# A change to a kernel

A Trainium2 kernel in Tile for eight cores. Each change is traced through the code before it is run; then its result is given, and at the end why.

## The inputs

From the reference program:

~~~python
D_MODEL = 2048
BATCH = 1
SEQ = 256
DEPTH = 2
GRID_W = 64
CTX_LEN = 256
N_MIXERS = 2
MIXER_MLA = 0
MIXER_FOURIER = 1
N_MLA_LAYERS = (DEPTH + 1) // 2
N_FNO_LAYERS = DEPTH // 2
N_HEADS = 16
Q_LORA = 512
KV_LORA = 512
QK_NOPE = 128
QK_ROPE = 64
V_DIM = 128
ROPE_BASE = 10000.0
Q_BLOCK = 128
SM_SCALE = (QK_NOPE + QK_ROPE) ** -0.5
FNO_GROUPS = 8
FNO_GROUP_DIM = D_MODEL // FNO_GROUPS
D_FF = 5632
CONV_W = 3
NORM_EPS = 1e-6
N_MOD = 6
kernel_name = "hybrid_mla_fnet_convffn_dit"
_drawn_inputs = setup_float32
def setup_float32(seed: int = 0) -> dict:
    key = jax.random.key(0)
    ks = jax.random.split(key, 20)
    nrm = jax.random.normal
    f32 = jnp.float32
    D = D_MODEL
    return {
        "x": nrm(ks[0], (BATCH, SEQ, D), f32),
        "c": nrm(ks[1], (BATCH, D), f32),
        "ctx": nrm(ks[2], (BATCH, CTX_LEN, D), f32),
        "c_ctx": nrm(ks[3], (D,), f32),
        "ada_w": nrm(ks[4], (DEPTH, D, N_MOD * D), f32) * D ** -0.5,
        "ada_b": nrm(ks[5], (DEPTH, N_MOD * D), f32) * 0.02,
        "norm1_g": 1.0 + 0.02 * nrm(ks[6], (DEPTH, D), f32),
        "norm2_g": 1.0 + 0.02 * nrm(ks[7], (DEPTH, D), f32),
        "mla_w_dqkv": nrm(ks[8], (N_MLA_LAYERS, D, Q_LORA + KV_LORA + QK_ROPE), f32) * D ** -0.5,
        "mla_q_norm_g": 1.0 + 0.02 * nrm(ks[9], (N_MLA_LAYERS, Q_LORA), f32),
        "mla_kv_norm_g": 1.0 + 0.02 * nrm(ks[10], (N_MLA_LAYERS, KV_LORA), f32),
        "mla_w_uq": nrm(ks[11], (N_MLA_LAYERS, Q_LORA, N_HEADS * (QK_NOPE + QK_ROPE)), f32) * Q_LORA ** -0.5,
        "mla_w_ukv": nrm(ks[12], (N_MLA_LAYERS, KV_LORA, N_HEADS * (QK_NOPE + V_DIM)), f32) * KV_LORA ** -0.5,
        "mla_w_o": nrm(ks[13], (N_MLA_LAYERS, N_HEADS * V_DIM, D), f32) * (N_HEADS * V_DIM) ** -0.5,
        "fno_w": nrm(ks[14], (N_FNO_LAYERS, D, D), f32) * D ** -0.5,
        "ffn_w_up": nrm(ks[15], (DEPTH, D, 2 * D_FF), f32) * D ** -0.5,
        "ffn_conv_w": nrm(ks[16], (DEPTH, CONV_W, 2 * D_FF), f32) * CONV_W ** -0.5,
        "ffn_conv_b": nrm(ks[17], (DEPTH, 2 * D_FF), f32) * 0.02,
        "ffn_w_down": nrm(ks[18], (DEPTH, D_FF, D), f32) * D_FF ** -0.5,
        "final_norm_g": 1.0 + 0.02 * nrm(ks[19], (D,), f32),
    }
def setup_float32(seed=0):
    import zlib
    import numpy as np
    out = dict(_drawn_inputs(seed))
    spreads = {}
    factors = {'norm1_g': 6.941,
     'norm2_g': 2.841,
     'mla_q_norm_g': 8.0,
     'mla_kv_norm_g': 8.0,
     'ffn_conv_b': 3.589,
     'final_norm_g': 2.922}
    for name, (base, spread) in spreads.items():
        noise = np.random.default_rng([zlib.crc32(name.encode()), seed]).standard_normal(out[name].shape)
        drawn = base * np.exp(spread * noise) if base else spread * noise
        out[name] = __import__('jax').numpy.asarray(drawn.astype(out[name].dtype))
    for name, factor in factors.items():
        out[name] = (out[name] * factor).astype(out[name].dtype)
    return out
def setup_inputs():
    return {k: jnp.asarray(v).astype(jnp.bfloat16) for k, v in setup_float32(0).items()}
~~~

## The kernel

This version passes the check below. Parts that the changes do not touch are left out, as marked.

~~~python
import numpy as np
import ml_dtypes
import concourse.bass as bass
import concourse.tile as tile
from concourse import mybir
BF = mybir.dt.bfloat16
F32 = mybir.dt.float32
F16 = mybir.dt.float16
ALU = mybir.AluOpType
ACTF = mybir.ActivationFunctionType
AX = mybir.AxisListType
DEP = mybir.DependencyInfo(mybir.DependencyClass.Sync, mybir.DependencyReason.DATA)
G8 = [list(range(8))]
A8 = ("core_a", "core_b", "hbm")
D = 2048
EPS = 1e-6
DFF = 5632
FF = DFF // 8
SM = 192 ** -0.5
CAP = 1100000
def input_shard_spec():
    return {
# ... lines 23 to 34 left out
def _tables():
# ... lines 36 to 54 left out
    C, S = np.cos(th) / 16.0, np.sin(th) / 16.0
# ... lines 56 to 60 left out
class _K:
    def __init__(self, tc, ins, outs):
        self.tc, self.nc, self.ins, self.outs = tc, tc.nc, ins, outs
        self.loads = []
        self.q = []
        self.pending = None
        self.ncoll = 0
    def load(self, out, in_):
        self.q.append((out, in_))
    def mark(self, name):
        self.q.append(name)
    def gate(self, ins, name):
        self.pending = ins
        self.pump(name)
    def pump(self, name):
        while True:
            e = self.q.pop(0)
            if isinstance(e, str):
                assert e == name, (e, name)
                return
            i = self.issue(*e)
            if self.pending is not None:
                self.tc.add_manual_dep(i.ins, self.pending.ins.name, DEP, reason="gate")
                self.pending = None
    def issue(self, out, in_):
# ... lines 86 to 90 left out
        for prev, m in reversed(self.loads):
            tot += m
            if tot > CAP:
                self.tc.add_manual_dep(i.ins, prev.ins.name, DEP, reason="window")
# ... lines 95 to 97 left out
    def coll(self, outs, sems):
        self.ncoll += 1
        return self.tc.collective(replica_groups=G8, shared_outs=outs, sems=sems)
    def run(self):
# ... lines 102 to 108 left out
        with contextlib.ExitStack() as st:
            P = lambda name, bufs=1: st.enter_context(tc.sbuf_pool(name=name, bufs=bufs))
# ... lines 111 to 115 left out
            ET = mybir.EngineType
            with tc.manual_schedule(engines={ET.PE, ET.Activation, ET.DVE, ET.Pool, ET.SP}):
                self.body(early_d, trig_d, late_d)
    def mm(self, shape=(128, 512), dt=F32):
        return self.psp.tile(list(shape), dt, name="mm", tag="mm")
    def sm(self, shape, dt=F32):
        return self.psm.tile(list(shape), dt, name="smt", tag="smt", bufs=2)
    def warm(self, n):
        ps = self.sm([128, 256])
        for _ in range(int(2 * n)):
            self.nc.tensor.matmul(ps[:], self.fill[:, 0:128], self.fill[:], start=True, stop=True)
    def body(self, early_d, trig_d, late_d):
        tc, nc, ins = self.tc, self.nc, self.ins
        cp, wp, tp = self.cp, self.wp, self.tp
        V, A, T, PL = nc.vector, nc.scalar, nc.tensor, nc.gpsimd
        T_ = lambda shape, dt, name, tag=None: cp.tile(list(shape), dt, name=name, tag=tag or name)
# ... lines 132 to 155 left out
        pls = [wp.tile([128, 8, 192 + 64 * i], F16, name=f"pl{i}", tag=f"dnw{i}", bufs=1) for i in range(2)]
        rc1 = [wp.tile([128, 8, 192 + 64 * i], F16, name=f"rc1{i}", tag="dnw2" if i else "late", bufs=1) for i in range(2)]
        G = {}
        ada = {}
        def load_ada(l, m, halves=None, brk=None, at=2):
            if halves:
                hs_ = [wp.tile([128, 8, 256], BF, name="adah", tag=t, bufs=1) for t in halves]
                sl = lambda k: (hs_[k // 8], k % 8)
            else:
                w = wp.tile([128, 16, 256], BF, name="adaw", tag="adaw", bufs=3)
                sl = lambda k: (w, k)
            src = ins["ada_w"][l, :, m * 2048 : (m + 1) * 2048][:, bass.ds(pid * 256, 256)]
            src = src.rearrange("(k p) n -> p k n", p=128)
            for q in range(4):
                t, o = sl(q * 4)
                if q == at and brk:
                    self.mark(brk)
                self.load(t[:, o : o + 4, :], src[:, q * 4 : q * 4 + 4, :])
            ada[l, m] = lambda k, c: sl(k)[0][:, sl(k)[1], c * 128 : (c + 1) * 128]
        load_ada(0, 1)
        wdq = wp.tile([128, 2, 1152], BF, name="wdq", tag="wdq", bufs=1)
# ... lines 177 to 180 left out
        wuq = wp.tile([128, 4, 512], BF, name="wuq")
        usrc = ins["mla_w_uq"].rearrange("o (t p) n -> p (o t) n", p=128)
        self.load(wuq[:, :, 0:384], usrc)
        wukv = wp.tile([128, 4, 512], BF, name="wukv", tag="wukv", bufs=1)
# ... lines 185 to 194 left out
        def load_col(w, src):
            for q in range(4):
                self.load(w[:, q * 4 : q * 4 + 4, :], src[:, q * 4 : q * 4 + 4, :])
        load_ada(0, 2)
        wo = wp.tile([128, 16, 256], BF, name="wo", tag="wo", bufs=1)
# ... lines 200 to 204 left out
        dnt = wp.tile([128, 2048], BF, name="dnt")
        def load_up(l, g, marks={}):
            c0, n, vo = ((0, 256, 256), (256, 448, 512))[g]
            w = wp.tile([128, 16, vo + n], BF, name=f"up{g}", tag=f"up{g}", bufs=1)
            wv = w[:].rearrange("p (r t) n -> p t r n", t=2)
            m = (4, 2)[g]
            i = 0
            for t in range(2):
                for r0 in range(0, 8, m):
                    for h in range(2):
                        if i in marks:
                            self.mark(marks[i])
                        i += 1
                        src = ins["ffn_w_up"][l][:, h * DFF : (h + 1) * DFF][:, bass.ds(pid * FF + c0, n)]
                        src = src.rearrange("(r t p) n -> p t r n", t=2, p=128)[:, t, r0 : r0 + m, :]
                        self.load(wv[:, t, r0 : r0 + m, h * vo : h * vo + n], src)
            up[l, g] = w
        def load_dn(l):
            src = ins["ffn_w_down"][l]
            ws = []
            for jj in range(3):
                w = wp.tile([128, 2 if jj < 2 else 1, 2048], BF, name="dnw", tag=f"dnw{jj}", bufs=1)
                for q in range(2 if jj < 2 else 1):
                    j = jj * 2 + q
                    for c in range(2):
                        cs_ = slice(c * 1024, (c + 1) * 1024)
                        self.load(w[:, q, cs_], src[j * 128 : (j + 1) * 128, cs_])
                    ws.append(w[:, q, :])
            self.load(dnt[0:64, :], src[640:704, :])
            ws.append(dnt[:])
            dn[l] = ws
# ... lines 236 to 251 left out
        A.activation(dum[:, 1:2], dum[:, 2:3], ACTF.Exp)
        act = T_([128, 6, 256], BF, "act")
        V.tensor_copy(ssp[:, 0:4], sst[:])
        V.tensor_tensor(ssp[:, 4:8], sst[:], ssp[:, 0:4], ALU.subtract)
# ... lines 256 to 273 left out
        gps = {}
        def gemv_mm(l, m, both=False):
            w = ada[l, m]
            n = 2 if both else 1
            ps = self.sm([128, 2, 2])
            for t in range(2):
                for k in range(16):
                    T.matmul(ps[:, t, 0:n], w(k, t), cs[:, k, 0:n],
                             start=k == 0, stop=k == 15)
            gps[l, m] = ps
        def gemv_add(l, m, both=False, out=None):
            ps = gps[l, m]
            o = out if out is not None else T_([128, 2, 2], F32, f"mod{l}{m}")
            b = adabv[:, l, m, :]
            if both:
                V.tensor_tensor(o[:], ps[:], b.unsqueeze(2).broadcast_to([128, 2, 2]), ALU.add)
            else:
                V.tensor_tensor(o[:, :, 0], ps[:, :, 0], b, ALU.add)
            mods[l, m] = o
            return o
        def gemv(l, m, both=False, out=None):
            gemv_mm(l, m, both)
            return gemv_add(l, m, both, out)
        def gvec(l, m, g, name, both=False, k=float(D) ** 0.5):
            o = mods[l, m]
            r = T_([128, 2, 2], F32, name)
            gs = T_([128, 2], F32, name + "s")
            V.tensor_scalar(gs[:], g, k, None, ALU.mult)
            for t in range(2):
                n = 2 if both else 1
                V.tensor_scalar(r[:, t, 0:n], o[:, t, 0:n], 1.0, gs[:, t : t + 1], ALU.add, ALU.mult)
            return r
# ... lines 306 to 313 left out
        for q in range(4):
            for t in range(2):
                for k in range(4 * q, 4 * q + 4):
                    T.matmul(gps[0, 1][:, t, :], ada[0, 1](k, t), cs[:, k, :],
                             start=k == 0 and t == 0, stop=k == 15 and t == 1)
            if q < 3:
                self.warm((1, 1.5, 1.5)[q])
            if q == 2:
                vps = self.mm([128, 28], BF)
                T.transpose(vps[:], rows[:, :], ident[0:28, 0:28])
                V.tensor_copy(vec[:], vps[:])
        gemv_add(0, 1, both=True)
        G1 = gvec(0, 1, n1g(0), "G1", both=True, k=1.0 / 16)
        self.warm(3.5)
        hs = T_([128, 2, 512], F16, "hs")
        for t in range(2):
# ... lines 330 to 332 left out
        with self.coll([r[:] for r in rc1] + [bpr[:]], 3) as cc:
            def wkv(t, c0):
                return wdq[:, t, c0 : c0 + 128]
# ... lines 336 to 373 left out
                        V.scalar_tensor_tensor(rr[:, :, o : o + 2 - a], tv[:, :, a:2], 1.0 / 16, lv[:, :, a:2], ALU.mult, ALU.mult)
                    dgr = T_([128, 2, 8, 32], F32, "dgr", "pT1")
                    for s in range(2):
                        V.tensor_tensor(dgr[:, s, :, :], sel[:, s, :].unsqueeze(1).broadcast_to([128, 8, 32]),
                                        rr[:, s, :].unsqueeze(2).broadcast_to([128, 8, 32]), ALU.mult)
            def send1(i):
                incs.append(cc.remote_dma_broadcast_einops(rc1[i][:], pls[i][:], remote_sem=cc.sems[i],
                                                           rearrange="R p S f -> S p R f"))
            send1(0)
            xT = T_([128, 2, 256], BF, "xT")
            V.tensor_copy(xT[:], xps_[0][:])
            gemv_mm(0, 0, both=True)
            self.warm(5)
            shr = T_([128, 2, 2], F16, "shr")
            for v in range(2):
                V.tensor_tensor(shr[:, :, 1 - v], gps[0, 0][:, :, v], adabv[:, 0, 0, :], ALU.add)
            psB = self.sm([128, 14])
            for j in range(4):
                for t in range(2):
                    T.matmul(psB[:, 3 * j : 3 * j + 1], wdq[:, t, j * 128 : (j + 1) * 128], shr[:, t, 1:2],
                             start=t == 0, stop=t == 1)
            for j in range(5):
                c0 = 512 + j * 128
                o = 3 * j + 1 if j < 4 else 12
                for t in range(2):
                    T.matmul(psB[:, o : o + 2], wkv(t, c0), shr[:, t, :], start=t == 0, stop=t == 1)
            self.warm(1.5)
            bp = T_([128, 14], F16, "bp")
            last = V.tensor_copy(bp[:], psB[:])
            self.gate(last, 'c')
            incb = cc.remote_dma_broadcast_einops(bpr[:], bp[:], remote_sem=cc.sems[2], repeat="R p f -> S p R f")
            send1(1)
            inc0, inc = incs
            psRB = self.mm([128, 160])
            for s in range(2):
                T.matmul(psRB[:], ones32[:], dgr[:, s, 0:5, :], start=s == 0, stop=s == 1)
            rb1 = T_([128, 5, 32], F32, "rb1", "pT0")
            V.tensor_copy(rb1[:], psRB[:].rearrange("p (c i) -> p c i", i=32))
            psE = self.sm([96, 1])
            for s in range(2):
                T.matmul(psE[:], dgr[:, s, 5:8, :], ones32[:, 0:1], start=s == 0, stop=s == 1)
            epsr = T_([96, 1], F32, "epsr")
            V.tensor_copy(epsr[:], psE[:])
            qrz = {}
            for h in range(2):
                qrz[h] = T_([128, 256], F16, f"qrz{h}")
                PL.memset(qrz[h][:], 0.0)
            PL.memset(act[64:128, 5, :], 0.0)
            PL.tensor_copy(wuq[:, :, 384:512].rearrange("p j (h f) -> p j h f", h=2),
                           wuq[:, :, 0:384].rearrange("p j (h f) -> p j h f", h=2)[:, :, :, 128:192])
            cvr = T_([8, 1408], BF, "cvr", "S0")
            for (nm, r0, n) in (("ffn_conv_w", 0, 6), ("ffn_conv_b", 6, 2)):
                src = ins[nm]
                src = src.rearrange("l k (h f) -> (l k) h f", h=2) if n == 6 else src.rearrange("l (h f) -> l h f", h=2)
                PL.dma_start(out=cvr[r0 : r0 + n, 0:1280].rearrange("a (h f) -> a h f", h=2),
                             in_=src[:, :, bass.ds(gpid * FF, 640)])
                PL.dma_start(out=cvr[r0 : r0 + n, 1280:1408].rearrange("a (h f) -> a h f", h=2),
                             in_=src[:, :, bass.ds(gpid * FF + 640, 64)])
            cc.wait_inc(cc.sems[0], inc0, acquire=[rc1[0][:]])
            cc.wait_inc(cc.sems[2], incb, acquire=[bpr[:]])
            cc.wait_inc(cc.sems[1], inc, acquire=[rc1[1][:]])
        load_ada(0, 3)
        load_up(0, 0, {3: 'd'})
        load_up(0, 1, {1: 'e'})
        load_dn(0)
        load_ada(0, 5)
        load_ada(1, 1)
        load_ada(1, 0)
        late = wp.tile([128, 1536], BF, name="late", tag="late", bufs=1)
        self.load(late[:, 0:1024], late_d[:, :])
        fno = wp.tile([128, 16, 256], BF, name="fno", tag="wo", bufs=1)
        load_col(fno, ins["fno_w"].rearrange("o (t p) n -> p (o t) n", p=128))
        load_ada(1, 2, halves=("wdq", "wukv"))
        load_ada(1, 4, halves=("wuq", "adax"), brk='f', at=0)
        load_ada(1, 3, brk='g', at=0)
        load_up(1, 0, {0: 'h', 5: 'i'})
        load_up(1, 1)
        load_dn(1)
        load_ada(1, 5)
        self.mark('j')
        rc2 = T_([128, 8, 448], F16, "rc2", "B0")
        with self.coll([rc2[:]], 1) as cc:
            vps = self.sm([128, 14], BF)
            T.transpose(vps[:], rowsB[:, :], ident[0:14, 0:14])
            V.tensor_copy(vecB[:], vps[:])
            for g in range(3):
                base = 4 if g == 0 else 8
                V.tensor_copy(gg[:, :, g], vecB[:, base : base + 4])
            csq = T_([128, 384], BF, "csq")
            cg = T_([128, 12, 32], F16, "cg", "x2")
            m2 = T_([128, 448], F16, "m2")
            bs = T_([128, 14], F32, "bs")
            V.tensor_reduce(bs[:], bpr[:].rearrange("p r c -> p c r"), AX.X, ALU.add)
            brb = T_([128, 448], F16, "brb")
            V.tensor_tensor(brb[:, 0:384].rearrange("p (j g i) -> p j g i", j=4, g=3),
                            bs[:, 0:12].rearrange("p (j g) -> p j g", g=3).unsqueeze(3).broadcast_to([128, 4, 3, 32]),
                            rb1[:, 2:5, :].unsqueeze(1).broadcast_to([128, 4, 3, 32]), ALU.mult)
            V.tensor_tensor(brb[:, 384:448].rearrange("p (g i) -> p g i", g=2),
                            bs[:, 12:14].unsqueeze(2).broadcast_to([128, 2, 32]), rb1[:, 3:5, :], ALU.mult)
            psA = [self.mm([128, 192 + 64 * i]) for i in range(2)]
            for i in range(2):
                n = 192 + 64 * i
                for r in range(8):
                    T.matmul(psA[i][:], ident, rc1[i][:, r, :], start=r == 0, stop=False)
                T.matmul(psA[i][:], ident, brb[:, 192 * i : 192 * i + n], start=False, stop=True)
                A.activation(csq[:, i * 192 : (i + 1) * 192], psA[i][:, 0:192], ACTF.Square)
            psC = self.sm([96, 1])
            for j in range(4):
                T.matmul(psC[:], csq[:, j * 96 : (j + 1) * 96], ones[:, 0:1], start=j == 0, stop=j == 3)
            krx = T_([128, 32], F16, "krx")
            V.tensor_tensor(krx[:], psA[1][:, 224:256], rb1[:, 1, :], ALU.mult)
            r2l = T_([96, 1], F32, "r2l")
            r2 = T_([96, 1], F32, "r2")
            V.tensor_scalar(r2l[:], psC[:], 1.0 / 512, epsr[:], ALU.mult, ALU.add)
            PL.tensor_tensor(r2[:], r2l[:], mhalf[0:96, 0:1], ALU.pow)
            psK = self.sm([128, 32])
            T.matmul(psK[:], rotT, krx[:], start=True, stop=True)
            for i in range(2):
                V.tensor_tensor(cg[:, i * 6 : i * 6 + 6, :], psA[i][:, 0:192].rearrange("p (a i) -> p a i", i=32),
                                gg[:, i * 2 : i * 2 + 2, :].rearrange("p j g -> p (j g)").unsqueeze(2).broadcast_to([128, 6, 32]),
                                ALU.mult)
            dg2 = T_([96, 96], F32, "dg2")
            V.tensor_scalar(dg2[:], ident[0:96, 0:96], r2[:], None, ALU.mult)
            psR = self.mm([128, 96])
            T.matmul(psR[:], ones32[0:96, :], dg2[:], start=True, stop=True)
            V.tensor_tensor(m2[:, 384:416], psA[1][:, 192:224], rb1[:, 0, :], ALU.mult)
            t3 = T_([128, 2, 32], F32, "t3")
            V.tensor_tensor(t3[:, 0, :], krx[:], trig_o[:, 0, :], ALU.mult)
            V.tensor_tensor(t3[:, 1, :], psK[:], trig_o[:, 1, :], ALU.mult)
            V.tensor_tensor(m2[:, 416:448], t3[:, 0, :], t3[:, 1, :], ALU.add)
            last = V.tensor_tensor(m2[:, 0:384].rearrange("p (j f) -> p j f", j=4),
                            cg[:].rearrange("p (j g) i -> p j (g i)", g=3),
                            psR[:].unsqueeze(1).broadcast_to([128, 4, 96]), ALU.mult)
            self.gate(last, 'd')
            inc = cc.remote_dma_broadcast_einops(rc2[:], m2[:], remote_sem=cc.sems[0], repeat="R p f -> S p R f")
            PL.memset(dnt[64:128, :], 0.0)
            cc.wait_inc(cc.sems[0], inc, acquire=[rc2[:]])
        cvp_ = []
        def conv_mm():
            cvv = T_([128, 11, 8], F32, "cvv")
            cvp = self.sm([128, 11, 8], BF)
            for ct in range(11):
                o = 1280 if ct == 10 else (ct % 2) * 640 + (ct // 2) * 128
                T.transpose(cvp[:, ct, :], cvr[:, o : o + 128], ident[0:8, 0:8])
            cvp_.append((cvv, cvp))
        def conv_ev():
            cvv, cvp = cvp_[0]
            V.tensor_copy(cvv[:], cvp[:])
            self.cw = lambda l, k, ct: cvv[:, ct, l * 3 + k : l * 3 + k + 1]
            self.cb = lambda l, ct: cvv[:, ct, 6 + l : 7 + l]
            for l in range(2):
                csum[l] = T_([128, 11], F32, f"csum{l}")
                V.tensor_reduce(csum[l][:], cvv[:, :, l * 3 : l * 3 + 3], AX.X, ALU.add)
        csum = {}
        self.warm(9)
        ckvc = T_([128, 4, 8, 64], F16, "ckvc", "S1")
        for j in range(4):
# ... lines 531 to 539 left out
        def qproj(h):
            ps = self.mm([128, 256])
            for j in range(4):
                T.matmul(ps[:], wuq[:, j, h * 192 : h * 192 + 128], cq(j), start=j == 0, stop=j == 3)
            qn[h] = T_([128, 256], F16, f"qn{h}")
            return ps
        def kproj(h):
            ps = self.mm()
            for j in range(4):
                T.matmul(ps[:], wukv[:, j, h * 256 : h * 256 + 128], ckv(j), start=j == 0, stop=j == 3)
            kn[h] = T_([128, 512], F16, f"kn{h}")
            A.copy(kn[h][:], ps[:])
# ... lines 552 to 554 left out
        t1 = tp.tile([128, 256], F32, name="t1", tag="a0", bufs=3)
        t2 = tp.tile([128, 256], F32, name="t2", tag="a1", bufs=2)
# ... lines 557 to 573 left out
        def scores(b):
            h, qt = b
            ps = self.mm()
            qs = slice(qt * 128, (qt + 1) * 128)
            T.matmul(ps[:], qn[h][:, qs], kn[h][:], start=True, stop=False)
            T.matmul(ps[:], qrz[h][:, qs], rc2[:, :, 384:448], start=False, stop=True)
            pss[b] = ps
        def soft1(b):
            nm = tp.tile([128, 1], F32, name="nm", bufs=4)
            V.tensor_reduce(nm[:], pss[b][:], AX.X, ALU.max, negate=True)
            p = tp.tile([128, 512], BF, name="p", bufs=4)
            su = tp.tile([128, 1], F32, name="su", bufs=4)
            A.activation(p[:], pss[b][:], ACTF.Exp, bias=nm[:], accum_out=su[:])
            ps_[b], nms[b] = p, su
        def soft2(b):
            ri = tp.tile([128, 1], F32, name="ri", bufs=4)
            V.reciprocal(ri[:], nms[b][:])
            dgs[b] = tp.tile([128, 128], BF, name="dg", bufs=4)
            PL.tensor_scalar(dgs[b][:], ident, ri[:], None, ALU.mult)
        def soft3(b):
            pt = self.mm([128, 4, 128])
            for kt in range(4):
                T.matmul(pt[:, kt, :], ps_[b][:, kt * 128 : (kt + 1) * 128], dgs[b][:], start=True, stop=True)
            pts[b] = pt
        def soft4(b):
            h, qt = b
            qs = slice(qt * 128, (qt + 1) * 128)
            (A.copy if qt else V.tensor_copy)(pTs[h][:, :, qs], pts[b][:])
        def vproj(kp):
            ps = self.mm([128, 2, 256])
            for k2 in range(2):
                kt = kp * 2 + k2
                for j in range(4):
                    T.matmul(ps[:, k2, :], ckvc[:, j, 2 * kt : 2 * kt + 2, :], vr(j),
                             start=j == 0, stop=j == 3)
            return ps
        with self.coll([o[:] for o in oall], 2) as cc:
# ... lines 611 to 616 left out
            def pv(h):
                ops = self.mm([128, 256])
                for kt in range(4):
                    T.matmul(ops[:], vt[:, kt, h * 128 : (h + 1) * 128], pTs[h][:, kt, :], start=kt == 0, stop=kt == 3)
                last = (A.copy if h else V.tensor_copy)(om[h][:], ops[:])
                if h:
                    self.gate(last, 'e')
                return cc.remote_dma_broadcast_einops(oall[h][:], om[h][:], remote_sem=cc.sems[h],
                                                      repeat="R p f -> S p R f")
# ... lines 626 to 634 left out
            inc = pv(1)
            gemv_mm(0, 2)
            gemv_mm(0, 4)
            gemv_add(0, 2)
            gemv_add(0, 4)
            G2 = gvec(0, 4, n2g(0), "G2_0")
            self.warm(6.5)
            gemv(0, 3)
            for h in range(2):
                cc.wait_inc(cc.sems[h], inc, acquire=[oall[h][:]])
        A.activation(dum[:, 3:4], dum[:, 2:3], ACTF.Silu)
        def colproj(w, src, pp, done):
            for h in range(2):
                for t in range(2):
                    for r in range(8):
                        T.matmul(pp[t][:], w[:, 2 * r + h, t * 128 : (t + 1) * 128], src[h][:, r, :],
                                 start=h == 0 and r == 0, stop=h == 1 and r == 7)
                    if h:
                        done(t)
        cw_ = lambda *a: self.cw(*a)
        cb_ = lambda *a: self.cb(*a)
        def ssq_tok(sq):
            ps = self.sm([128, 2])
            for s in range(2):
                for t in range(2):
                    T.matmul(ps[:, s : s + 1], sq[:, t, s * 128 : (s + 1) * 128], ones[:, 0:1],
                             start=t == 0, stop=t == 1)
            return ps
        def rstd_tok(view, name):
            tot = T_([128, 2], F32, name + "t")
            V.tensor_reduce(tot[:], view.rearrange("p r s -> p s r"), AX.X, ALU.add)
            r = T_([128, 2], F32, name)
            tote = T_([128, 2], F32, name + "e")
            V.tensor_scalar(tote[:], tot[:], D * EPS, None, ALU.add)
            PL.tensor_tensor(r[:], tote[:], mhalf[:, 0:2], ALU.pow)
            return r
        def ffn(l, proj, g1, res, x, Gm, gate, out, gap1, gap2, gap3, post, late_gate=None, tail=None):
# ... lines 672 to 684 left out
            sq = tp.tile([128, 2, 256], BF, name="sqx", tag="sqx")
            with self.coll([r[:] for r in rcv] + [ssr_[:]], 3) as cc:
                pp = [self.mm([128, 256]) for _ in range(2)]
                incs = []
                def done(t):
                    V.scalar_tensor_tensor(pay[t][:, 0:256], pp[t][:], gG[:, t, :], rG[:, t, :], ALU.mult, ALU.add)
                    incs.append(cc.remote_dma_broadcast_einops(rcv[t][:], pay[t][:], remote_sem=cc.sems[t],
                                                               repeat="R p f -> S p R f"))
                    V.scalar_tensor_tensor(x[:, t, :], pp[t][:], g1[:, t, 0:1], res(t), ALU.mult, ALU.add)
                    A.activation(sq[:, t, :], x[:, t, :], ACTF.Square)
                proj(pp, done)
                inc = incs[0]
                self.warm(2)
                ps = ssq_tok(sq)
                self.gate(V.tensor_copy(ssy[:], ps[:]), 'fj'[l])
                inc2 = cc.remote_dma_broadcast_einops(ssr_[:], ssy[:], remote_sem=cc.sems[2], repeat="R p f -> S p R f")
                for t in range(2):
                    cc.wait_inc(cc.sems[t], inc, acquire=[rcv[t][:]])
                cc.wait_inc(cc.sems[2], inc2, acquire=[ssr_[:]])
            for f in gap1:
                f()
            if tail:
                for t in range(2):
                    V.tensor_scalar(xF[:, t, :], x[:, t, :], fg[:, t : t + 1], None, ALU.mult)
            rt = rstd_tok(ssr_[:], f"rf{l}")
            dgf = T_([128, 2, 128], F32, f"dgf{l}", "dgf")
            for s in range(2):
                V.tensor_scalar(dgf[:, s, :], ident, rt[:, s : s + 1], None, ALU.mult)
            sv, ups = {}, {}
            def up_mm(cts, t):
                cts = cts if isinstance(cts, (list, range)) else [cts]
                if t == 0:
                    for ct in cts:
                        ups[ct] = self.mm([128, 257])
                m = 2 if len(cts) > 1 else 8
                for r0 in range(0, 8, m):
                    for ct in cts:
                        g, o = (0, (ct % 2) * 256 + (ct // 2) * 128) if ct < 4 else (1, 384 if ct == 10 else (ct % 2) * 512 + (ct // 2 - 2) * 128)
                        for r in range(r0, r0 + m):
                            T.matmul(ups[ct][:], up[l, g][:, 2 * r + t, o : o + 128], rcv[t][:, r, 0:257],
                                     start=t == 0 and r == 0, stop=t == 1 and r == 7)
            for ct in range(4):
                up_mm(ct, 0)
            up_mm(0, 1)
            rps = self.sm([128, 256])
            T.matmul(rps[:], ones32[:], dgf[:].rearrange("p s f -> p (s f)"), start=True, stop=True)
            rb = T_([128, 256], F32, f"rb{l}", "kn1")
            A.copy(rb[:], rps[:])
            st, m0s = {}, {}
            def conv1(ct):
                ps = ups[ct]
                v = tp.tile([128, 258], F32, name="vt_", bufs=3)
                V.tensor_tensor(v[:, 1:257], ps[:, 0:256], rb[:], ALU.mult)
                V.tensor_scalar(v[:, 0:258:257], ps[:, 256:257].broadcast_to([128, 2]), -1.0, None, ALU.mult)
                bb = tp.tile([128, 1], F32, name="bb", bufs=4)
                V.scalar_tensor_tensor(bb[:], ps[:, 256:257], csum[l][:, ct : ct + 1], cb_(l, ct), ALU.mult, ALU.add)
                a0 = tp.tile([128, 256], F32, name="a0", tag="a0", bufs=3)
                A.activation(a0[:], v[:, 1:257], ACTF.Identity, scale=cw_(l, 1, ct), bias=bb[:])
                if ct < 8:
                    m0s[ct] = tp.tile([128, 256], F32, name="m0", bufs=2)
                    A.activation(m0s[ct][:], v[:, 0:256], ACTF.Copy, scale=cw_(l, 0, ct))
                st[ct] = (v, a0)
            def conv2(ct):
                v, a0 = st[ct]
                a1 = tp.tile([128, 256], F32, name="a1", tag="a1", bufs=2)
                if ct < 8:
                    PL.tensor_tensor(a1[:], a0[:], m0s[ct][:], ALU.add)
                else:
                    V.scalar_tensor_tensor(a1[:], v[:, 0:256], cw_(l, 0, ct), a0[:], ALU.mult, ALU.add)
                a2 = tp.tile([128, 256], BF, name="a2", bufs=5)
                V.scalar_tensor_tensor(a2[:], v[:, 2:258], cw_(l, 2, ct), a1[:], ALU.mult, ALU.add)
                sv[ct] = a2
                if ct == 10:
                    sg = tp.tile([64, 256], BF, name="sgt", bufs=1)
                    A.activation(sg[:], a2[64:128, :], ACTF.Silu)
                    sv["g"] = sg
                elif ct % 2:
                    sg = tp.tile([128, 256], BF, name="sg", bufs=2)
                    A.activation(sg[:], a2[:], ACTF.Silu)
                    sv["g"] = sg
            def conv3(ct):
                if ct == 10:
                    V.tensor_tensor(act[0:64, 5, :], sv[10][0:64, :], sv["g"][:], ALU.mult)
                elif ct % 2:
                    V.tensor_tensor(act[:, ct // 2, :], sv[ct - 1][:], sv["g"][:], ALU.mult)
            for ct in range(13):
                if ct == 7:
                    PL.tensor_copy(up[l, 1][:, :, 448:512], up[l, 1][:, :, 896:960])
                if ct < 11:
                    if ct == 4:
                        up_mm(range(4, 9), 0)
                        up_mm(9, 0)
                    if ct:
                        up_mm(ct, 1)
                    if ct == 9:
                        up_mm(10, 0)
                    conv1(ct)
                if 0 <= ct - 2 < 11:
                    conv3(ct - 2)
                if 0 <= ct - 1 < 11:
                    conv2(ct - 1)
            yp = T_([128, 8, 256], BF, f"yp{l}0", "S0")
            yr = T_([128, 8, 256], BF, f"yr{l}0", f"{'AB'[l]}0")
            yp1 = T_([128, 2, 8, 128], BF, f"yp{l}1", "S1")
            yr1 = T_([128, 2, 8, 128], BF, f"yr{l}1", f"{'AB'[l]}1")
            parts = [(yp[:], yr[:])] + [(yp1[:, u, :, :], yr1[:, u, :, :]) for u in range(2)]
            Wd = dn[l]
            sums = {}
            SL = ((0, slice(0, 256)), (1, slice(0, 128)), (1, slice(128, 256)))
            def ysum_mm(i, s=None):
                sl = SL[i][1]
                cs_ = slice(s * 128, s * 128 + 128) if s is not None else slice(0, sl.stop - sl.start)
                ps = self.mm([128, cs_.stop - cs_.start])
                for r in range(8):
                    T.matmul(ps[:], ident, parts[i][1][:, r, cs_], start=r == 0, stop=r == 7)
                sums[i, s] = (SL[i][0], cs_ if s is not None else sl, ps)
            def ysum_ev(i, s=None):
                t, sl, ps = sums[i, s]
                V.scalar_tensor_tensor(out[:, t, sl], ps[:], gate[:, t, 0:1], x[:, t, sl], ALU.mult, ALU.add)
                post(t, sl)
            def ysum(i, s=None):
                ysum_mm(i, s)
                ysum_ev(i, s)
            with self.coll([p[1] for p in parts] + (tail.outs if tail else []), 8 if tail else 3) as cc:
                dps, incs = {}, []
                def send(i):
                    incs.append(cc.remote_dma_broadcast_einops(parts[i][1], parts[i][0], remote_sem=cc.sems[i],
                                                               rearrange="R p S f -> S p R f"))
                def down_mm(t, s2, js):
                    if js[0] == 0:
                        dps[s2] = self.mm([128, 2, 256])
                    ps = dps[s2]
                    for q in range(2):
                        f0 = (s2 * 2 + q) * 256 + t * 128
                        for j in js:
                            T.matmul(ps[:, q, :], Wd[j][:, f0 : f0 + 128], act[:, j, :],
                                     start=j == 0 and q == 0, stop=j == 5 and q == 1)
                for s2 in range(4):
                    down_mm(0, s2, (0, 1, 2, 3))
                if l == 0:
                    PL.tensor_scalar(late[:, 1024:1536].rearrange("p (t n) -> p t n", t=2),
                                     late[:, 0:1024].rearrange("p (t n) -> p t n", t=2)[:, :, 256:512], -1.0, None, ALU.mult)
                if late_gate:
                    late_gate()
                for s2 in range(4):
                    down_mm(0, s2, (4, 5))
                    (V.tensor_copy if s2 % 2 else A.copy)(yp[:, s2 * 2 : s2 * 2 + 2, :], dps[s2][:])
                send(0)
                for u in range(2):
                    for i, (q0, n) in enumerate(((0, 4), (4, 2), (6, 2)) if u else ((0, 4), (4, 4))):
                        ps = self.mm([128, n, 128])
                        for q in range(n):
                            f0 = (q0 + q) * 256 + 128
                            for j in range(6):
                                T.matmul(ps[:, q, :], Wd[j][:, f0 : f0 + 128], act[:, j, u * 128 : (u + 1) * 128],
                                         start=j == 0, stop=j == 5)
                        last = (A.copy if i == 1 else V.tensor_copy)(yp1[:, u, q0 : q0 + n, :], ps[:])
                    send(1 + u)
                if l == 0:
                    self.gate(last, 'g')
                cc.wait_inc(cc.sems[0], incs[0], acquire=[parts[0][1]])
                if tail:
                    cc.wait_inc(cc.sems[1], incs[1], acquire=[parts[1][1]])
                    ysum_mm(0, 0)
                    ysum_ev(0, 0)
                    tail.xg(sums[0, 0])
                    ysum_mm(1)
                    ysum_ev(1)
                    tail.xg(sums[1, None])
                    ysum_mm(0, 1)
                    tail.ssq(cc, 0)
                    tail.send(cc, 0)
                    tail.xg(sums[0, 1])
                    ysum_ev(0, 1)
                    tail.send(cc, 1)
                    tail.rt(cc, 0)
                    cc.wait_inc(cc.sems[2], incs[2], acquire=[parts[2][1]])
                    ysum_mm(2)
                    ysum_ev(2)
                    tail.xg(sums[2, None])
                    tail.ssq(cc, 1)
                    tail.send(cc, 2)
                    tail.finish(cc)
                    return
                ysum(0)
                for f in gap2:
                    f()
                cc.wait_inc(cc.sems[1], incs[1], acquire=[parts[1][1]])
                ysum(1)
                for f in gap3:
                    f()
                cc.wait_inc(cc.sems[2], incs[2], acquire=[parts[2][1]])
            ysum(2)
        x1 = T_([128, 2, 256], F32, "x1")
        x2 = T_([128, 2, 256], F32, "x2")
        def mod1(m, g=None):
            def f():
                gemv(1, m)
                if g is not None:
                    G[m] = gvec(1, m, g, f"G{m}b")
            return f
        gemv5 = T_([128, 2, 2], F32, "mod05")
        hf = T_([128, 2, 256], BF, "hf", "dgf")
        shf = T_([128, 2], BF, "shf")
        sqf = tp.tile([128, 2, 256], BF, name="sqx", tag="sqx")
        def hf_ev(t):
            return V.tensor_scalar(hf[:, t, :], x2[:, t, :], G[1][:, t, 0:1], None, ALU.mult)
        def post0(t, sl):
            A.activation(sqf[:, t, sl], x2[:, t, sl], ACTF.Square)
        ffn(0, lambda *a: colproj(wo, oall, *a), mods[0, 2], lambda t: xT[:, t, :], x1, G2, gemv5, x2,
            [lambda: (conv_mm(), conv_ev())], [mod1(1, n1g(1)), lambda: hf_ev(0)], [], post0, lambda: gemv(0, 5, out=gemv5))
        sspay = T_([128, 2], BF, "sspay")
        ssr = T_([128, 8, 2], BF, "ssr")
        with self.coll([ssr[:]], 1) as cc:
            self.gate(hf_ev(1), 'h')
            ps = ssq_tok(sqf)
            V.tensor_copy(sspay[:], ps[:])
            inc = cc.remote_dma_broadcast_einops(ssr[:], sspay[:], remote_sem=cc.sems[0], repeat="R p f -> S p R f")
            cc.wait_inc(cc.sems[0], inc, acquire=[ssr[:]])
        csd = late[:, 0:1024].rearrange("p (t n) -> p t n", t=2)
        nsn = late[:, 1024:1536].rearrange("p (t n) -> p t n", t=2)
        dps = []
        for s in range(2):
            ps = self.mm()
            for t in range(2):
                T.matmul(ps[:], hf[:, t, s * 128 : (s + 1) * 128], csd[:, t, :], start=t == 0, stop=t == 1)
            dps.append(ps)
        gemv_mm(1, 0)
        self.warm(3.5)
        rtf = rstd_tok(ssr[:], "rtf")
        gemv_add(1, 0)
        V.tensor_scalar(shf[:], mods[1, 0][:, :, 0], 16.0, None, ALU.mult)
        tv2 = lambda ap, t: ap.rearrange("p (c n) -> p c n", c=2)[:, :, t * 128 : (t + 1) * 128]
        abt = [T_([128, 2, 2, 128], BF, f"ab{t}", ("hs", "xtok")[t]) for t in range(2)]
        for t in range(2):
            V.tensor_scalar(abt[t][:, 1, :, :], tv2(dps[1][:], t), rtf[:, 1:2], None, ALU.mult)
            A.activation(abt[t][:, 0, :, :], tv2(dps[0][:], t), ACTF.Copy, scale=rtf[:, 0:1])
        fm = [T_([128, 256], BF, f"fm{t}") for t in range(2)]
        fall = [T_([128, 8, 256], BF, f"fall{t}", f"B{t}") for t in range(2)]
        with self.coll([f[:] for f in fall], 2) as cc:
            for t in range(2):
                ps = self.mm([128, 256])
                for s in range(2):
                    T.matmul(ps[:], abt[t][:, s, 0, :], csd[:, s, 0:256], start=s == 0, stop=False)
                    T.matmul(ps[:], abt[t][:, s, 1, :], nsn[:, s, :],
                             start=False, stop=False)
                for k in range(2):
                    T.matmul(ps[:, 0:1], csd[:, k, t * 128 : (t + 1) * 128], shf[:, k : k + 1],
                             start=False, stop=k == 1)
                last = A.copy(fm[t][:], ps[:])
                if t:
                    self.gate(last, 'i')
                inc = cc.remote_dma_broadcast_einops(fall[t][:], fm[t][:], remote_sem=cc.sems[t],
                                                     repeat="R p f -> S p R f")
            for t in range(2):
                cc.wait_inc(cc.sems[t], inc, acquire=[fall[t][:]])
        gemv(1, 2)
        mod1(4, n2g(1))()
        gemv(1, 3)
        x3 = T_([128, 2, 256], F32, "x3", "x1")
        x4 = T_([128, 2, 256], F32, "x4", "x2")
        mod15 = T_([128, 2, 2], F32, "mod15")
        fg = T_([128, 2], F32, "fg")
        V.tensor_scalar(fg[:], vecB[:, 12:14], float(D) ** 0.5, None, ALU.mult)
        xg = T_([128, 2, 256], BF, "xg", "trig")
        sqe = tp.tile([128, 2, 256], BF, name="sqx", tag="sqx")
        gF = T_([128, 2], F32, "gF")
        xF = T_([128, 2, 256], F32, "xF", "pT1")
        def tail_prep():
            gemv(1, 5, out=mod15)
            V.tensor_tensor(gF[:], mod15[:, :, 0], fg[:], ALU.mult)
        def post1(t, sl):
            A.activation(sqe[:, t, sl], x4[:, t, sl], ACTF.Square)
        fsp = [T_([128, 2], BF, f"fsp{s}") for s in range(2)]
        fsr = [T_([128, 8, 2], BF, f"fsr{s}") for s in range(2)]
        fp = [T_([128, 256 if i == 0 else 128], BF, f"fpay{i}", ("om0", "om1", "fm0")[i]) for i in range(3)]
        fr = [wp.tile([128, 8, 256 if i == 0 else 128], BF, name=f"frcv{i}", tag=("wo", "late", "wuq")[i], bufs=1)
              for i in range(3)]
        od = self.outs[0].rearrange("o (s p) (r f) -> p (o s) r f", p=128, r=8)
        for s in range(2):
            V.memset(fsp[s][:], 0.0)
        fin, rts = {}, {}
        class Tail:
            outs = [f[:] for f in fsr] + [f[:] for f in fr]
            def xg(_, e):
                t, sl, ps = e
                V.scalar_tensor_tensor(xg[:, t, sl], ps[:], gF[:, t : t + 1], xF[:, t, sl], ALU.mult, ALU.add)
            def send(_, cc, i):
                ts = (range(2), (0,), (1,))[i]
                sl = slice(128, 256) if i else slice(0, 128)
                tps = self.mm([128, 128 * len(ts)], BF)
                for n, t in enumerate(ts):
                    T.transpose(tps[:, n * 128 : (n + 1) * 128], xg[:, t, sl], ident)
                (V.tensor_copy if i == 2 else A.copy)(fp[i][:], tps[:])
                fin[i] = cc.remote_dma_broadcast_einops(fr[i][:], fp[i][:], remote_sem=cc.sems[3 + i], repeat="R p f -> S p R f")
            def ssq(_, cc, s):
                ps = self.sm([128, 1])
                for t in range(2):
                    T.matmul(ps[:], sqe[:, t, s * 128 : (s + 1) * 128], ones[:, 0:1], start=t == 0, stop=t == 1)
                V.tensor_copy(fsp[s][:, 0:1], ps[:])
                fin[3 + s] = cc.remote_dma_broadcast_einops(fsr[s][:], fsp[s][:], remote_sem=cc.sems[6 + s], repeat="R p f -> S p R f")
            def rt(_, cc, s):
                cc.wait_inc(cc.sems[6 + s], fin[3 + s], acquire=[fsr[s][:]])
                tot = T_([128, 1], F32, f"rtlt{s}")
                V.tensor_reduce(tot[:], fsr[s][:], AX.XY, ALU.add)
                V.tensor_scalar(tot[:], tot[:], D * EPS, None, ALU.add)
                rts[s] = T_([128, 1], F32, f"rtl{s}")
                PL.tensor_tensor(rts[s][:], tot[:], mhalf[:, 0:1], ALU.pow)
            def finish(self_, cc):
                ots = [[T_([128, 4, 256], BF, f"ot{s}{c}", f"{'SA'[c]}{s}") for c in range(2)] for s in range(2)]
                def scale(i, c, eng=None):
                    s = 1 if i else 0
                    fs_ = slice(0, 256) if i == 0 else slice((i - 1) * 128, i * 128)
                    o, a = ots[s][c][:, :, fs_], fr[i][:, 4 * c : 4 * c + 4, :]
                    if eng is A:
                        A.activation(o, a, ACTF.Copy, scale=rts[s][:])
                    else:
                        V.tensor_scalar(o, a, rts[s][:], None, ALU.mult)
                def store(s, c):
                    (A if c else nc.sync).dma_start(out=od[:, s, 4 * c : 4 * c + 4, :], in_=ots[s][c][:])
                cc.wait_inc(cc.sems[3], fin[0], acquire=[fr[0][:]])
                scale(0, 0)
                store(0, 0)
                scale(0, 1, A)
                store(0, 1)
                self_.rt(cc, 1)
                cc.wait_inc(cc.sems[4], fin[1], acquire=[fr[1][:]])
                for c in range(2):
                    scale(1, c, A if c else V)
                cc.wait_inc(cc.sems[5], fin[2], acquire=[fr[2][:]])
                for c in range(2):
                    scale(2, c, A if c else V)
# ... lines 1017 to 1019 left out
def kernel(tc: tile.TileContext, ins: dict, outs: list) -> None:
    _K(tc, ins, outs).run()
~~~

## The check

Each version is built for the chip and then run in the instruction-level simulator with its race detector on. The run must end, and the outputs must be finite and agree with the reference within bounds. A version can fail by a data race, a semaphore race, a deadlock, NaN or inf, wrong values, a read of memory that it has not written, or a refusal by the build. The simulator fills memory that was never written with NaN and refuses most reads of bytes that still belong to an earlier tile. Tile gives a tile its slot at its first write; tiles of one tag take their slots in the order in which the code first writes them, while other ready work may be reordered; a deadlock over slots is found when the kernel is built.

## Change 1, to the kernel above

~~~diff
--- before.py
+++ after.py
@@ -446,7 +446,7 @@
         load_ada(1, 2, halves=("wdq", "wukv"))
         load_ada(1, 4, halves=("wuq", "adax"), brk='f', at=0)
         load_ada(1, 3, brk='g', at=0)
-        load_up(1, 0, {0: 'h', 5: 'i'})
+        load_up(1, 0, {0: 'h', 4: 'i'})
         load_up(1, 1)
         load_dn(1)
         load_ada(1, 5)
@@ -757,32 +757,35 @@
                 if ct == 10:
                     sg = tp.tile([64, 256], BF, name="sgt", bufs=1)
                     A.activation(sg[:], a2[64:128, :], ACTF.Silu)
-                    sv["g"] = sg
+                    sv["g", ct] = sg
                 elif ct % 2:
                     sg = tp.tile([128, 256], BF, name="sg", bufs=2)
                     A.activation(sg[:], a2[:], ACTF.Silu)
-                    sv["g"] = sg
+                    sv["g", ct] = sg
             def conv3(ct):
                 if ct == 10:
-                    V.tensor_tensor(act[0:64, 5, :], sv[10][0:64, :], sv["g"][:], ALU.mult)
+                    V.tensor_tensor(act[0:64, 5, :], sv[10][0:64, :], sv["g", ct][:], ALU.mult)
                 elif ct % 2:
-                    V.tensor_tensor(act[:, ct // 2, :], sv[ct - 1][:], sv["g"][:], ALU.mult)
-            for ct in range(13):
+                    V.tensor_tensor(act[:, ct // 2, :], sv[ct - 1][:], sv["g", ct][:], ALU.mult)
+            for ct in range(12):
                 if ct == 7:
                     PL.tensor_copy(up[l, 1][:, :, 448:512], up[l, 1][:, :, 896:960])
                 if ct < 11:
                     if ct == 4:
                         up_mm(range(4, 9), 0)
                         up_mm(9, 0)
-                    if ct:
+                        up_mm([4, 5], 1)
+                    elif ct and ct != 5:
                         up_mm(ct, 1)
                     if ct == 9:
                         up_mm(10, 0)
                     conv1(ct)
-                if 0 <= ct - 2 < 11:
+                if 0 <= ct - 2 < 9:
                     conv3(ct - 2)
                 if 0 <= ct - 1 < 11:
                     conv2(ct - 1)
+            conv3(9)
+            conv3(10)
             yp = T_([128, 8, 256], BF, f"yp{l}0", "S0")
             yr = T_([128, 8, 256], BF, f"yr{l}0", f"{'AB'[l]}0")
             yp1 = T_([128, 2, 8, 128], BF, f"yp{l}1", "S1")
@@ -819,8 +822,9 @@
                         for j in js:
                             T.matmul(ps[:, q, :], Wd[j][:, f0 : f0 + 128], act[:, j, :],
                                      start=j == 0 and q == 0, stop=j == 5 and q == 1)
-                for s2 in range(4):
-                    down_mm(0, s2, (0, 1, 2, 3))
+                for js in ((0, 1, 2), (3,)):
+                    for s2 in range(4):
+                        down_mm(0, s2, js)
                 if l == 0:
                     PL.tensor_scalar(late[:, 1024:1536].rearrange("p (t n) -> p t n", t=2),
                                      late[:, 0:1024].rearrange("p (t n) -> p t n", t=2)[:, :, 256:512], -1.0, None, ALU.mult)
@@ -910,10 +914,11 @@
                 T.matmul(ps[:], hf[:, t, s * 128 : (s + 1) * 128], csd[:, t, :], start=t == 0, stop=t == 1)
             dps.append(ps)
         gemv_mm(1, 0)
-        self.warm(3.5)
+        self.warm(2)
         rtf = rstd_tok(ssr[:], "rtf")
         gemv_add(1, 0)
         V.tensor_scalar(shf[:], mods[1, 0][:, :, 0], 16.0, None, ALU.mult)
+        gemv_mm(1, 2)
         tv2 = lambda ap, t: ap.rearrange("p (c n) -> p c n", c=2)[:, :, t * 128 : (t + 1) * 128]
         abt = [T_([128, 2, 2, 128], BF, f"ab{t}", ("hs", "xtok")[t]) for t in range(2)]
         for t in range(2):
@@ -938,7 +943,8 @@
                                                      repeat="R p f -> S p R f")
             for t in range(2):
                 cc.wait_inc(cc.sems[t], inc, acquire=[fall[t][:]])
-        gemv(1, 2)
+        gemv_add(1, 2)
+        self.warm(2.5)
         mod1(4, n2g(1))()
         gemv(1, 3)
         x3 = T_([128, 2, 256], F32, "x3", "x1")
~~~

### Trace

1. The hunks, in order.
 - `load_up(1, 0, {0: 'h', 4: 'i'})`: mark `'i'` moves one load earlier in the queue `self.q`; tag `up0`.
 - `conv2`/`conv3`: the gate tile gets the key `("g", ct)`; tags `sg` (2), `sgt` (1), `a2` (5).
 - Conv loop: 12 trips, with `conv3(9)` and `conv3(10)` after it; second-half matmuls of tiles 4 and 5 go together through `up_mm([4, 5], 1)`; PSUM tag `mm`.
 - `down_mm`: the pass (0,1,2,3) is split into (0,1,2) and (3,); four `mm` banks, `act`, `Wd`.
 - `gemv_mm(1, 2)` moves ahead of the FNO collective, `gemv_add(1, 2)` stays after it; warm counts change; PSUM tag `smt` (2).

2. Does the moved mark leave a load unissued, or trip `assert e == name`? `load_up(1, 0)` has m = 4, so i runs 0..7 (t, r0, h). The queue becomes `'h'`, loads 0..3, `'i'`, loads 4..7, `load_up(1,1)`, `load_dn(1)`, `load_ada(1,5)`, `'j'`. Marks keep their order h, i, j. `self.gate(last, 'i')` now pumps four loads where it pumped five; load 4 (t=1, r0=0, h=0) is issued by gate `'j'`, inside `ffn(1)`. The first reader of `up[1, 0]` is `up_mm(ct, 0)`, in program text after `self.gate(V.tensor_copy(ssy[:], ps[:]), 'fj'[l])`. Every byte of the tile therefore has its writer issued before the first read.

3. Can the new gate dependency close a cycle? Load 4 now carries the manual dependency on the `ssy` copy. That copy needs `ssq_tok(sq)`, which needs `proj`, `fall` and `fno`; none reads `up[1, 0]`. The window dependencies added in `issue` point to earlier loads only. No cycle arises from the printed lines.

4. Do the keys match? `conv2(ct)` writes `sv["g", ct]` for odd ct and for 10; `conv3(ct)` reads the same key under the same conditions. The first trips: ct=2 runs `conv3(0)`, which does nothing, then `conv2(1)`. ct=3 runs `conv3(1)`, with `sv[0]` and `sv["g", 1]` both set. ct=7: `conv3(5)` finds `sv[4]` and `sv["g", 5]`, set at ct=5 and ct=6. ct=10: `conv3(8)` does nothing, `conv2(9)` sets `sv["g", 9]`. ct=11: 9 < 9 is false, `conv2(10)` sets `sv["g", 10]`. Then `conv3(9)` and `conv3(10)` run. Under the old single key, `conv3(9)` after `conv2(10)` would have taken the 64-partition tile; the new key prevents exactly that.

5. Do the rotating slots survive the later `conv3(9)`? `a2` has five slots: when tile 10 is written, tiles 0 to 5 have had their last reads, by `conv3(5)` at ct=7 at the latest; tile 8, which `conv3(9)` still reads, keeps its own slot. `sg` tiles come for ct 1, 3, 5, 7, 9; nothing allocates `sg` between `conv2(9)` and `conv3(9)`, since tile 10 uses `sgt`. In layer 1 the first `sg` follows both `conv3` calls of layer 0. `act` slots 0..3 come from ct 1, 3, 5, 7, slot 4 from `conv3(9)`, slot 5 rows 0..63 from `conv3(10)`, rows 64..127 from the early memset. All six are written before `down_mm` in program order, and every operand is SBUF on the Vector engine as before.

6. Is any up projection skipped or done twice for t=1? ct 0: the call before the loop. ct 1..3: the `elif`. ct 4: the `if ct == 4` branch does 4 and 5. ct 5: `ct != 5` is false, so nothing. ct 6..10: the `elif`. Each exactly once. For the list, m = 2: r0 = 0, 2, 4, 6 alternates ct 4 (group 1, o=0) and ct 5 (o=512), flags `start` False, `stop` at r=7. The Trainium skill's PSUM page says a starting matmul clears bits across its whole bank and quadrants; here each `ups` tile has its own bank and no start falls between, so both sums keep accumulating. `conv1(5)` one trip later reads a complete bank.

7. Can the earlier matmuls block the PE queue over `mm` slots? The bufs of `psp` are in left-out lines. The new call allocates nothing (t=1), and its allocating predecessors `up_mm(range(4, 9), 0)` and `up_mm(9, 0)` stand in the same order as before, after `conv1(3)`. Ten tiles and then number 10 at ct=9 are requested with the same set of earlier `conv1` calls in front. The order of first writes is unchanged. `rcv[1]` was already read by `up_mm(0, 1)`, so no new arrival is needed. The Pool compaction `up[l, 1][:, :, 448:512]` at ct=7 still precedes tile 10, the only reader of 384:512; tiles 4 and 5 read 0:128 and 512:640, disjoint from the written columns.

8. Does splitting `down_mm` break accumulation? First pass, js=(0,1,2): `js[0] == 0` allocates `dps[s2]`; q=0 j=0 starts and clears the bank, q=1 j=0 has no start, finds its columns' bits clear and overwrites. Second pass, js=(3,): no allocation, no start, adds on both halves. Final pass (4,5): adds, `stop` at j=5, q=1. All four banks are simultaneously open, as they already were before (4,5). `Wd[3]` is `dnw1`, q=1, loaded by `load_dn`. Sums are the same terms in the same order.

9. Is `ada[1, 2]` loaded at the earlier read? Its loads stand before mark `'f'` (`load_ada(1, 4, ..., brk='f', at=0)` follows), so `gate(..., 'f')` in `ffn(0)` issues them, well ahead. Their slots `wdq` and `wukv` were last read in the MLA section. Loads before them in the queue: `fno` waits for `wo`, read in `ffn(0)`'s `proj`; `ada(1, 0)` is needed by the preceding `gemv_mm(1, 0)` anyway. Nothing there waits for PE work behind `gemv_mm(1, 2)`. `cs` has long been written.

10. Does holding `gps[1, 2]` across the collective exhaust the two `smt` slots? Sequence: `gemv_mm(1,0)` takes one slot, `warm(2)` the other, and `gemv_mm(1,2)` whichever is free first: that of `warm(2)` after its matmuls, or that of `gemv_mm(1,0)` after `gemv_add(1,0)` reads it. That add is on the Vector queue behind `rstd_tok`, which waits for `ssr`, sent before; it does not wait for later PE work. Between there and `gemv_add(1,2)` only `self.mm` tiles appear (the `fm` loop). Then `warm(2.5)` takes a free slot, five matmuls with no reader, and `mod1(4, ...)` takes whichever is free by then: `gemv_add(1,2)`, issued earlier on the Vector queue, frees the one it reads, and `warm(2.5)` frees its own after its last matmul. No wait points forward.

11. Is the held PSUM content intact? Two sequential groups, t=0 complete, then t=1 starts in the same bank: bits are cleared but the data of t=0 stays, and nothing accumulates on it later. The bank differs from those of `mm`. `mods[1, 2]` is set before `ffn(1)` takes it as `g1`.

12. Weighing: no hunk leaves an unwritten byte, a wrong key or a forward wait. The riskiest new access is the PSUM tile of `gemv_mm(1, 2)`, live across the FNO collective with two slots; it is closed by the absence of any `self.sm` call before `gemv_add(1, 2)`, together with `gemv_add(1, 0)` standing ahead. The remaining doubt is in the left-out lines. The forecast is that the check is passed.

Verdict before the run: it passes the check (chance of passing: 92 in 100).

### Result

The version passed the check.

## Why change 1 passed

A near version was refused by the build:

~~~text
AssertionError: tensor_tensor partition size mismatch: AP[0] has 128 partitions, AP[2] has 64 partitions
~~~

From that version to this one:

~~~diff
--- before.py
+++ after.py
@@ -758,14 +758,14 @@
                     sg = tp.tile([64, 256], BF, name="sgt", bufs=1)
                     A.activation(sg[:], a2[64:128, :], ACTF.Silu)
-                    sv["g"] = sg
+                    sv["g", ct] = sg
                 elif ct % 2:
                     sg = tp.tile([128, 256], BF, name="sg", bufs=2)
                     A.activation(sg[:], a2[:], ACTF.Silu)
-                    sv["g"] = sg
+                    sv["g", ct] = sg
             def conv3(ct):
                 if ct == 10:
-                    V.tensor_tensor(act[0:64, 5, :], sv[10][0:64, :], sv["g"][:], ALU.mult)
+                    V.tensor_tensor(act[0:64, 5, :], sv[10][0:64, :], sv["g", ct][:], ALU.mult)
                 elif ct % 2:
-                    V.tensor_tensor(act[:, ct // 2, :], sv[ct - 1][:], sv["g"][:], ALU.mult)
+                    V.tensor_tensor(act[:, ct // 2, :], sv[ct - 1][:], sv["g", ct][:], ALU.mult)
             for ct in range(12):
                 if ct == 7:
~~~

The place most likely to break is the end of the conv loop. With `range(12)`, the guard `0 <= ct - 2 < 9` stops at `conv3(8)`. The last trip therefore runs `conv2(10)`, and only after the loop come `conv3(9)` and `conv3(10)`. `conv2(10)` stores the `[64, 256]` tile `sgt`, while `conv3(9)` needs the `[128, 256]` tile `sg` of ct 9. The line `sv["g", ct] = sg`, read back as `sv["g", ct][:]`, keeps the two apart.

The near version has one key, `sv["g"]`. There `conv3(9)` multiplies `sv[8][:]` by `sgt` into `act[:, 4, :]`: the output and the first input have 128 partitions, and `sgt` has 64. That is the message exactly: AP[0] 128, AP[2] 64. The build stops, so no program exists. The rule, that output and input partition counts of a `tensor_tensor` must agree, comes from the message.

The kernel before change 1 also had the single key. It was protected by order: at ct=11 `conv3(ct - 2)`, which is `conv3(9)`, stood before `conv2(ct - 1)`, which is `conv2(10)`. Of earlier tiles, ct=7 calls `conv3(5)` before `conv2(6)`, and an even ct below 10 stores no gate, so only ct 9 and 10 can collide.

On a chip. No chip run of this version is shown, and a pass in the simulator leaves that open.

The trace in hindsight. The forecast was right. Step 4 decided it: it ran ct=10 and ct=11 by hand and stated that under the old key `conv3(9)` "would have taken the 64-partition tile", which the near version's refusal confirms. Recounted: eight loads split 4 and 4, `up_mm` columns 0:128 and 512:640, five matmuls in `warm(2.5)`. Step 12 named the PSUM tile of `gemv_mm(1, 2)` as riskiest; a deadlock over its two slots would have been found when the kernel was built. Step 7 left the `mm` slot count open because it is not printed, and step 11's use of `mods[1, 2]` as `g1` rests on left-out lines.

To carry over. When a software-pipelined loop is shortened and its last consumers are moved behind a later producer, check every value passed through a dictionary key that several trips share: the consumer may find the later trip's tile, here one of another partition count.
